# A change to a kernel

A Trainium2 kernel in Tile. Each change is traced through the code before it is run; then its result is given, and at the end why.

## The inputs

From the reference program:

~~~python
D_MODEL = 1024
BATCH = 1
SEQ = 512
DEPTH = 1
CHUNK = 64
CONV_WIDTH = D_MODEL // 2
CONV_GROUPS = 8
CONV_K = 3
ATTN_HEADS = 8
HEAD_DIM = 64
ATTN_WIDTH = ATTN_HEADS * HEAD_DIM
N_BRANCH = 2
Q_BLOCK = 128
FFN_HIDDEN = 2816
FFN_CONV_K = 3
EPS = 1e-6
IN_SPLITS = (CONV_WIDTH, CONV_WIDTH, CONV_WIDTH, ATTN_WIDTH, ATTN_WIDTH, ATTN_WIDTH, ATTN_HEADS, N_BRANCH * D_MODEL)
IN_WIDTH = sum(IN_SPLITS)
kernel_name = "hybrid_gated_conv_fox_convffn"
_drawn_inputs = setup_inputs
def setup_inputs(seed: int = 0) -> dict:
    key = jax.random.key(seed)
    ks = jax.random.split(key, 16)
    f32 = jnp.float32
    L = DEPTH
    x = jax.random.normal(ks[0], (BATCH, SEQ, D_MODEL), f32)
    norm_mix_g = 1.0 + 0.02 * jax.random.normal(ks[1], (L, D_MODEL), f32)
    w_in = jax.random.normal(ks[2], (L, D_MODEL, IN_WIDTH), f32) * D_MODEL ** -0.5
    b_f = 2.0 + 0.5 * jax.random.normal(ks[3], (L, ATTN_HEADS), f32)
    b_gate = 0.02 * jax.random.normal(ks[4], (L, N_BRANCH * D_MODEL), f32)
    conv_mix_w = jax.random.normal(ks[5], (L, CONV_K, CONV_WIDTH), f32) * CONV_K ** -0.5
    w_out_conv = jax.random.normal(ks[6], (L, CONV_WIDTH, D_MODEL), f32) * CONV_WIDTH ** -0.5
    w_out_attn = jax.random.normal(ks[7], (L, ATTN_WIDTH, D_MODEL), f32) * ATTN_WIDTH ** -0.5
    w_o = jax.random.normal(ks[8], (L, D_MODEL, D_MODEL), f32) * D_MODEL ** -0.5
    norm_ffn_g = 1.0 + 0.02 * jax.random.normal(ks[9], (L, D_MODEL), f32)
    w_up = jax.random.normal(ks[10], (L, D_MODEL, 2 * FFN_HIDDEN), f32) * D_MODEL ** -0.5
    conv_ffn_w = jax.random.normal(ks[11], (L, FFN_CONV_K, 2 * FFN_HIDDEN), f32) * FFN_CONV_K ** -0.5
    w_down = jax.random.normal(ks[12], (L, FFN_HIDDEN, D_MODEL), f32) * FFN_HIDDEN ** -0.5
    norm_f_g = 1.0 + 0.02 * jax.random.normal(ks[13], (D_MODEL,), f32)
    return {"x": x, "norm_mix_g": norm_mix_g, "w_in": w_in, "b_f": b_f, "b_gate": b_gate,
            "conv_mix_w": conv_mix_w, "w_out_conv": w_out_conv, "w_out_attn": w_out_attn,
            "w_o": w_o, "norm_ffn_g": norm_ffn_g, "w_up": w_up, "conv_ffn_w": conv_ffn_w,
            "w_down": w_down, "norm_f_g": norm_f_g}
def setup_inputs(seed=0):
    import zlib
    import numpy as np
    out = dict(_drawn_inputs(seed))
    spreads = {}
    factors = {'norm_mix_g': 2.673, 'b_gate': 8.0, 'norm_ffn_g': 11.562, 'norm_f_g': 7.506}
    for name, (base, spread) in spreads.items():
        noise = np.random.default_rng([zlib.crc32(name.encode()), seed]).standard_normal(out[name].shape)
        drawn = base * np.exp(spread * noise) if base else spread * noise
        out[name] = __import__('jax').numpy.asarray(drawn.astype(out[name].dtype))
    for name, factor in factors.items():
        out[name] = (out[name] * factor).astype(out[name].dtype)
    return out
~~~

## The kernel

This version passes the check below.

~~~python
from contextlib import ExitStack
import concourse.bass as bass
import concourse.tile as tile
from concourse import mybir
from concourse.masks import make_identity
from concourse._compat import with_exitstack
F32 = mybir.dt.float32
F32R = mybir.dt.float32r
AF = mybir.ActivationFunctionType
ALU = mybir.AluOpType
P = 128
D = 1024
S = 512
KB = D // P
NT = S // P
H = 8
HD = 64
CW = 512
FFN = 2816
NP = FFN // P
EPS = 1e-6
NWARM = 8
NPP = 4
NCT = 5
POOL_OUT = (1, 3, 5)
BIG = 1e30
G1, G2, GF, BG, CM, CF, BF = 0, 8, 16, 24, 40, 52, 184
ME, MO = 185, 186
NV = 187
VW = 4 * HD + H
WC = 2 * (S + H)
@with_exitstack
def block_kernel(ctx, tc, xT, vecs, wv, win, wmix, wo, wup, wdn, outT):
    nc = tc.nc
    PSUM = bass.MemoryType.PSUM
    cp = ctx.enter_context(tc.tile_pool(name="cp", bufs=1))
    wp = ctx.enter_context(tc.tile_pool(name="wp", bufs=2))
    ps = ctx.enter_context(tc.tile_pool(name="ps", bufs=1, space=PSUM))
    def bank(i, name):
        return ps.tile([P, S], F32, tag=f"b{i}", name=name)
    def ring(*ids):
        st = [0]
        def f(name):
            st[0] += 1
            return bank(ids[(st[0] - 1) % len(ids)], name)
        return f
    vec = cp.tile([P, NV], F32, tag="vec", name="vec")
    nc.gpsimd.dma_start(vec, vecs)
    def col(i):
        return vec[:, i : i + 1]
    ident = cp.tile([P, P], F32, tag="ident", name="ident")
    make_identity(nc, ident)
    ones = cp.tile([P, P], F32, tag="ones", name="ones")
    nc.vector.memset(ones, 1.0)
    strip = cp.tile([P, S], F32, tag="strip", name="strip")
    nc.gpsimd.memset(strip, 0.0)
    nc.gpsimd.affine_select(
        out=strip[:, 3 * P :],
        in_=strip[:, 3 * P :],
        compare_op=ALU.is_ge,
        fill=BIG,
        base=0,
        pattern=[[-1, P]],
        channel_multiplier=1,
    )
    warm = bank(7, "warm")
    for i in range(NWARM):
        nc.tensor.matmul(warm[:, :P], ones, ones, start=True, stop=True)
    def chunk(src, name, ncol=D):
        raw = wp.tile([P, WC], F32, tag="raw", name=f"raw_{name}", bufs=3)[:, :ncol]
        nc.sync.dma_start(raw, src)
        hi = wp.tile([P, WC], F32R, tag="whi", name=f"whi_{name}", bufs=2)[:, :ncol]
        lo = wp.tile([P, WC], F32R, tag="wlo", name=f"wlo_{name}", bufs=2)[:, :ncol]
        nc.scalar.activation(hi, raw, AF.Copy)
        nc.vector.tensor_sub(lo, raw, hi.bitcast(F32))
        return hi, lo
    def mm3(out, wh, wl, xh, xl, start, stop):
        nc.tensor.matmul(out, wh, xh, start=start, stop=False)
        nc.tensor.matmul(out, wl, xh, start=False, stop=False)
        nc.tensor.matmul(out, wh, xl, start=False, stop=stop)
    ex = cp.tile([P, NT], F32, tag="ex", name="ex")
    nc.gpsimd.memset(ex, -0.5)
    def rstd_of(sums, blocks, bc, bb, name):
        n = len(blocks)
        pc = bank(bc, f"pc_{name}")
        for i, sq in enumerate(sums):
            for t in range(n):
                nc.tensor.matmul(
                    pc[:, t : t + 1], sq[:, t * P : (t + 1) * P], ones[:, 0:1],
                    start=i == 0 and t == 0, stop=i == len(sums) - 1 and t == n - 1,
                )
        ms = cp.tile([P, NT], F32, tag="ms", name=f"ms_{name}", bufs=2)
        nc.vector.tensor_scalar(ms[:, :n], pc[:, :n], 1.0 / D, EPS, op0=ALU.mult, op1=ALU.add)
        rc = cp.tile([P, NT], F32, tag="rc", name=f"rc_{name}", bufs=2)
        nc.gpsimd.tensor_tensor(rc[:, :n], ms[:, :n], ex[:, :n], op=ALU.pow)
        dg = cp.tile([P, NT, P], F32, tag="dg", name=f"dg_{name}")
        for t in range(n):
            nc.vector.tensor_scalar_mul(dg[:, t, :], ident, rc[:, t : t + 1])
        pb = bank(bb, f"pb_{name}")
        nc.tensor.matmul(
            pb[:, : n * P], ones, dg.rearrange("p a b -> p (a b)")[:, : n * P], start=True, stop=True
        )
        return rc, pb
    def rstd_sb(pb, name):
        rb = cp.tile([P, S], F32, tag="rb", name=f"rb_{name}")
        nc.scalar.activation(rb, pb, AF.Copy)
        return rb
    ab = ExitStack()
    abp = ab.enter_context(tc.tile_pool(name="abp", bufs=1))
    xgh = abp.tile([P, KB, S], F32R, tag="xgh", name="xgh")
    xgl = abp.tile([P, KB, S], F32R, tag="xgl", name="xgl")
    oth = abp.tile([P, 4, S], F32R, tag="oth", name="oth")
    otl = abp.tile([P, 4, S], F32R, tag="otl", name="otl")
    ych = abp.tile([P, 4, S], F32R, tag="ych", name="ych")
    ycl = abp.tile([P, 4, S], F32R, tag="ycl", name="ycl")
    at = ExitStack()
    ap = at.enter_context(tc.tile_pool(name="ap", bufs=1, side="right"))
    def ct(name):
        return ap.tile([P, S], F32, tag="ct", name=name, bufs=NCT)
    vh = ap.tile([P, NT, 4, 3, HD], F32R, tag="vh", name="vh")
    vl = ap.tile([P, NT, 4, 3, HD], F32R, tag="vl", name="vl")
    for t in (vh, vl):
        nc.gpsimd.memset(t.bitcast(F32)[:, :, :, 1, :], 0.0)
    ssq = cp.tile([P, S], F32, tag="ssq", name="ssq1")
    pa = [bank(t, f"pa{t}") for t in range(NT)]
    pb_ = [bank(4 + t, f"pb{t}") for t in range(NT // 2)]
    pb = [pb_[t // 2][:, (t % 2) * 4 * HD : (t % 2 + 1) * 4 * HD] for t in range(NT)]
    xs2 = None
    for kb in range(KB):
        if kb % 2 == 0:
            xs2 = ap.tile([P, 2, S], F32, tag="qt" if kb < 4 else "ka", name=f"xs{kb}", bufs=2)
        xs = xs2[:, kb % 2, :]
        nc.sync.dma_start(xs, xT[:, kb, :])
        wh, wl = chunk(wv[kb], f"v{kb}", S + H)
        nc.scalar.activation(xgh[:, kb, :], xs, AF.Copy, scale=col(G1 + kb))
        nc.vector.scalar_tensor_tensor(
            xgl[:, kb, :], xs, col(G1 + kb), xgh.bitcast(F32)[:, kb, :], op0=ALU.mult, op1=ALU.subtract
        )
        if kb == 0:
            nc.scalar.activation(ssq, xs, AF.Square)
        else:
            sq = ap.tile([P, S], F32, tag="pp", name=f"sq{kb}", bufs=NPP)
            nc.scalar.activation(sq, xs, AF.Square)
            nc.gpsimd.tensor_add(ssq, ssq, sq)
        if kb == KB - 1:
            rc1, pb1 = rstd_of([ssq], range(NT), 6, 7, "n1")
            rb1 = rstd_sb(pb1, "n1")
        for t in range(NT):
            ts = slice(t * P, (t + 1) * P)
            xh, xl = xgh[:, kb, ts], xgl[:, kb, ts]
            mm3(pa[t][:, :VW], xh, xl, wh[:, :VW], wl[:, :VW], kb == 0, kb == KB - 1)
            mm3(pb[t], xh, xl, wh[:, VW:], wl[:, VW:], kb == 0 and t % 2 == 0, kb == KB - 1 and t % 2 == 1)
    fr = ap.tile([4 * H, S], F32R, tag="fr", name="fr")
    zn = ap.tile([P, NT, 4, H], F32, tag="zn", name="zn")
    for t in range(NT):
        src = pa[t][:, 4 * HD : VW].unsqueeze(1).to_broadcast([P, 4, H])
        nc.vector.tensor_scalar_mul(zn[:, t], src, rc1[:, t : t + 1])
    pz = bank(6, "pz")
    for t in range(NT):
        nc.tensor.transpose(
            pz[: 4 * H, t * P : (t + 1) * P], zn[:, t].rearrange("p a b -> p (a b)"), ident
        )
    def forget():
        n = 4 * H
        bf, me, mo = vec[:n, BF : BF + 1], vec[:n, ME : ME + 1], vec[:n, MO : MO + 1]
        z, e, o = ct("fz")[:n, :], ct("fe")[:n, :], ct("fo")[:n, :]
        nc.scalar.activation(e, pz[:n, :], AF.Abs, bias=bf)
        nc.scalar.activation(e, e, AF.Exp, scale=-1.0)
        nc.scalar.activation(e, e, AF.Ln, bias=1.0)
        nc.vector.tensor_scalar(z, pz[:n, :], bf, 0.0, op0=ALU.add, op1=ALU.min)
        nc.vector.tensor_sub(z, z, e)
        nc.gpsimd.memset(o, 1.0)
        nc.vector.tensor_tensor_scan(e, o, z, 0.0, op0=ALU.mult, op1=ALU.add)
        hi = ap.tile([n, S], F32R, tag="ct", name="fh", bufs=NCT)
        nc.scalar.activation(hi, e, AF.Copy)
        nc.vector.tensor_sub(e, e, hi.bitcast(F32))
        nc.vector.tensor_scalar_mul(e, e, mo)
        nc.vector.scalar_tensor_tensor(fr, hi.bitcast(F32), me, e, op0=ALU.mult, op1=ALU.add)
    forget()
    for t in range(NT):
        for g, (p, w) in enumerate(((pa[t], 4 * HD), (pb[t], 4 * HD))):
            src = p[:, :w].rearrange("p (a b c) -> p a b c", a=2, b=2)
            for e in range(2):
                pr = slice(2 * g, 2 * g + 2)
                nc.scalar.activation(vh[:, t, pr, 2 * e, :], src[:, :, e, :], AF.Copy, scale=rc1[:, t : t + 1])
                nc.vector.scalar_tensor_tensor(
                    vl[:, t, pr, 2 * e, :], src[:, :, e, :], rc1[:, t : t + 1],
                    vh.bitcast(F32)[:, t, pr, 2 * e, :], op0=ALU.mult, op1=ALU.subtract,
                )
    def proj(idx, name, evac, bank):
        st = {}
        def half(i):
            if i == 0:
                st["w"] = chunk(win[idx], name)
                st["p"] = bank(f"p_{name}")
            wh, wl = st["w"]
            for kb in range(4 * i, 4 * i + 4):
                ks = slice(kb * P, (kb + 1) * P)
                mm3(st["p"], wh[:, ks], wl[:, ks], xgh[:, kb, :], xgl[:, kb, :], kb == 0, kb == KB - 1)
            if i == 1:
                evac(st["p"])
        return [lambda: half(0), lambda: half(1)]
    QB = [ap.tile([P, 2, S], F32R, tag=f"qb{i}", name=f"qb{i}") for i in range(2)]
    KBt = [ap.tile([P, 2, S], F32R, tag=f"kb{i}", name=f"kb{i}") for i in range(2)]
    for t in (*QB, *KBt):
        nc.gpsimd.memset(t.bitcast(F32)[HD : HD + 4, :, :], 1.0)
    QT, KA = {}, {}
    def evac_qk(pr, isq):
        def f(p):
            nm = f"{'q' if isq else 'k'}{pr}"
            t = ct(f"t_{nm}")
            if isq:
                nc.vector.scalar_tensor_tensor(t, p, -(HD ** -0.5), rb1, op0=ALU.mult, op1=ALU.mult)
            else:
                nc.vector.tensor_mul(t, p, rb1)
            hi = ap.tile([P, S], F32R, tag="qkh", name=f"h_{nm}", bufs=1)
            lo = ap.tile([P, S], F32R, tag="qkl", name=f"l_{nm}", bufs=1)
            nc.scalar.activation(hi, t, AF.Copy)
            nc.vector.tensor_sub(lo, t, hi.bitcast(F32))
            a = ap.tile([P, 2, S], F32R, tag="qt" if isq else "ka", name=f"a_{nm}", bufs=2)
            b = (QB if isq else KBt)[pr % 2]
            (QT if isq else KA)[pr] = a
            for e in range(2):
                hs = slice(e * HD, (e + 1) * HD)
                def mv(dst, src):
                    nc.sync.dma_start(dst.bitcast(F32), src.bitcast(F32))
                mv(a[:HD, e, :], hi[hs, :])
                mv(a[HD:, e, :], (lo if isq else hi)[hs, :])
                mv(b[:HD, e, :], (hi if isq else lo)[hs, :])
                h = 2 * pr + e
                f0 = h + (2 * H if isq else 0)
                r = HD + (0 if isq else 2)
                mv(b[r : r + 2, e, :], fr[f0 : f0 + H + 1 : H, :])
        return f
    def taps(u, z, w):
        nc.scalar.activation(u, z, AF.Copy, scale=col(w + 2))
        nc.vector.scalar_tensor_tensor(
            u[:, 1:], z[:, : S - 1], col(w + 1), u[:, 1:], op0=ALU.mult, op1=ALU.add
        )
        nc.vector.scalar_tensor_tensor(
            u[:, 2:], z[:, : S - 2], col(w), u[:, 2:], op0=ALU.mult, op1=ALU.add
        )
    cst = {}
    def evac_cc(i):
        def f(p):
            cst[i] = ct(f"cc{i}")
            nc.vector.tensor_mul(cst[i], p, rb1)
        return f
    def evac_cin(i):
        def f(p):
            z, u = ct(f"z{i}"), ct(f"u{i}")
            nc.vector.tensor_mul(z, p, rb1)
            nc.gpsimd.tensor_mul(z, z, cst[i])
            taps(u, z, CM + 3 * i)
            cst[i] = u
        return f
    def evac_cb(i):
        def f(p):
            y = ct(f"y{i}")
            nc.vector.tensor_mul(y, p, rb1)
            nc.gpsimd.tensor_mul(y, y, cst[i])
            nc.scalar.activation(ych[:, i, :], y, AF.Copy)
            nc.vector.tensor_sub(ycl[:, i, :], y, ych.bitcast(F32)[:, i, :])
        return f
    PT, PA = {}, {}
    def scores(pr, e, qb):
        n = (qb + 1) * P
        nn = max(n, 256)
        qs = slice(qb * P, (qb + 1) * P)
        s = bank_s(f"s{pr}{e}{qb}")
        nc.tensor.matmul(s[:, :nn], QT[pr][:, e, qs], KA[pr][:, e, :nn], start=True, stop=False)
        nc.tensor.matmul(
            s[:, :nn], QB[pr % 2][: HD + 4, e, qs], KBt[pr % 2][: HD + 4, e, :nn], start=False, stop=True
        )
        m = ap.tile([P, 4], F32, tag="m", name=f"m{pr}{e}{qb}", bufs=6)
        nc.vector.tensor_tensor_reduce(
            s[:, :n], s[:, :n], strip[:, S - n :], 1.0, 3.0e38, ALU.add, ALU.min, m[:, 0:1]
        )
        pt = ap.tile([P, S], F32, tag="pp", name=f"pp{pr}{e}{qb}", bufs=NPP)
        nc.scalar.activation(
            pt[:, :n], s[:, :n], AF.Exp, scale=-1.0, bias=m[:, 0:1], accum_out=m[:, 1:2]
        )
        nc.vector.reciprocal(m[:, 2:3], m[:, 1:2])
        nc.gpsimd.tensor_scalar(pt[:, :n], pt[:, :n], m[:, 2:3], 0.0, op0=ALU.mult, op1=ALU.add)
        PA[pr, e, qb] = pt
    def transp(pr, e, qb):
        n = (qb + 1) * P
        half, r = qb // 2, qb % 2
        if r == 0:
            PT[pr, e, half] = [
                ap.tile([P, 2 * half + 2, 2 * P], F32R, tag=f"pt{x}{half}", name=f"pt{x}{pr}{e}{half}", bufs=2) for x in "hl"
            ]
        th, tl = PT[pr, e, half]
        pt = PA.pop((pr, e, qb))
        tp = bank_t(f"tp{pr}{e}{qb}")
        for kb in range(qb + 1):
            ks = slice(kb * P, (kb + 1) * P)
            nc.tensor.transpose(tp[:, ks], pt[:, ks], ident)
        rs = slice(r * P, (r + 1) * P)
        src = tp[:, :n].rearrange("p (a b) -> p a b", b=P)
        nc.scalar.activation(th[:, : qb + 1, rs], src, AF.Copy)
        nc.vector.tensor_sub(tl[:, : qb + 1, rs], src, th.bitcast(F32)[:, : qb + 1, rs])
    def attend(pr, half):
        o = bank(7, f"o{pr}{half}")
        nk = 2 * half + 2
        for e in range(2):
            th, tl = PT.pop((pr, e, half))
            for kb in range(nk):
                cs = slice(P, 2 * P) if kb == nk - 1 else slice(0, 2 * P)
                wh = vh[:, kb, pr, e : e + 2, :].rearrange("p a b -> p (a b)")
                wl = vl[:, kb, pr, e : e + 2, :].rearrange("p a b -> p (a b)")
                mm3(
                    o[:, cs], wh, wl, th[:, kb, cs], tl[:, kb, cs],
                    e == 0 and kb == 0, e == 1 and kb == nk - 1,
                )
        hs = slice(half * 2 * P, (half + 1) * 2 * P)
        nc.scalar.activation(oth[:, pr, hs], o[:, : 2 * P], AF.Copy)
        nc.vector.tensor_sub(otl[:, pr, hs], o[:, : 2 * P], oth.bitcast(F32)[:, pr, hs])
    def run_all(fs):
        for f in fs:
            f()
    first = ring(7, 0, 1, 2)
    run_all(proj(12, "q0", evac_qk(0, True), first))
    run_all(proj(16, "k0", evac_qk(0, False), first))
    run_all(proj(13, "q1", evac_qk(1, True), first))
    run_all(proj(17, "k1", evac_qk(1, False), first))
    acc, bank_s, bank_t = ring(0, 1, 2), ring(3, 4), ring(5, 6)
    def conv(i):
        return (
            proj(4 + i, f"cc{i}", evac_cc(i), acc)
            + proj(8 + i, f"cin{i}", evac_cin(i), acc)
            + proj(i, f"cb{i}", evac_cb(i), acc)
        )
    def qk(pr):
        return proj(12 + pr, f"q{pr}", evac_qk(pr, True), acc) + proj(16 + pr, f"k{pr}", evac_qk(pr, False), acc)
    fill = conv(0) + qk(2) + conv(1) + qk(3) + conv(2) + conv(3)
    units = [(pr, e, qb) for pr in range(4) for hf in range(2) for qb in (2 * hf, 2 * hf + 1) for e in range(2)]
    LT, LA = 3, 5
    for i in range(max(len(units) + LA, len(fill))):
        if i < len(units):
            scores(*units[i])
        if i < len(fill):
            fill[i]()
        if 0 <= i - LT < len(units):
            transp(*units[i - LT])
        if 0 <= i - LA < len(units):
            pr, e, qb = units[i - LA]
            if e == 1 and qb % 2 == 1:
                attend(pr, qb // 2)
    at.close()
    acc = ring(*range(8))
    xp = ctx.enter_context(tc.tile_pool(name="xp", bufs=1, side="right"))
    x1 = xp.tile([P, KB, S], F32, tag="x1", name="x1")
    x1h = xp.tile([P, KB, S], F32R, tag="x1h", name="x1h")
    x1l = xp.tile([P, KB, S], F32R, tag="x1l", name="x1l")
    mg = ExitStack()
    mp = mg.enter_context(tc.tile_pool(name="mp", bufs=1))
    mh = mp.tile([P, KB, S], F32R, tag="mh", name="mh")
    ml = mp.tile([P, KB, S], F32R, tag="ml", name="ml")
    def mt(name):
        return mp.tile([P, S], F32, tag="mt", name=name, bufs=6)
    def evac_gate(idx, dst):
        def f(p):
            g = mt(f"g{idx}")
            nc.vector.tensor_mul(g, p, rb1)
            nc.scalar.activation(g, g, AF.Sigmoid, bias=col(BG + idx))
            dst.append(g)
        return f
    for j in range(KB):
        gs = []
        run_all(proj(20 + j, f"ga{j}", evac_gate(j, gs), acc))
        run_all(proj(28 + j, f"gb{j}", evac_gate(8 + j, gs), acc))
        wh, wl = chunk(wmix[j], f"mix{j}")
        yc, ya = acc(f"yc{j}"), acc(f"ya{j}")
        for pp, hh, ll, o in ((yc, ych, ycl, 0), (ya, oth, otl, 4)):
            for k in range(4):
                ks = slice((o + k) * P, (o + k + 1) * P)
                mm3(pp, wh[:, ks], wl[:, ks], hh[:, k, :], ll[:, k, :], k == 0, k == 3)
        a, b = gs
        nc.vector.tensor_mul(a, a, yc)
        nc.vector.tensor_mul(b, b, ya)
        nc.gpsimd.tensor_add(a, a, b)
        nc.scalar.activation(mh[:, j, :], a, AF.Copy)
        nc.vector.tensor_sub(ml[:, j, :], a, mh.bitcast(F32)[:, j, :])
    ssq2 = cp.tile([P, S], F32, tag="ssq", name="ssq2", bufs=1)
    def square_into(ssq, x, first, pool, name):
        if first:
            nc.scalar.activation(ssq, x, AF.Square)
        else:
            sq = pool.tile([P, S], F32, tag="sq", name=name, bufs=2)
            nc.scalar.activation(sq, x, AF.Square)
            nc.gpsimd.tensor_add(ssq, ssq, sq)
    def lead(srcs, names, xh, xl):
        w = [chunk(s, n) for s, n in zip(srcs, names)]
        p = [acc(f"p_{n}") for n in names]
        for kbs in (range(KB - 1), (KB - 1,)):
            for (wh, wl), q in zip(w, p):
                for kb in kbs:
                    ks = slice(kb * P, (kb + 1) * P)
                    mm3(q, wh[:, ks], wl[:, ks], xh[:, kb, :], xl[:, kb, :], kb == 0, kb == KB - 1)
        return p
    def block(src, name, xh, xl):
        wh, wl = chunk(src, name)
        q = acc(f"p_{name}")
        for kb in range(KB):
            ks = slice(kb * P, (kb + 1) * P)
            mm3(q, wh[:, ks], wl[:, ks], xh[:, kb, :], xl[:, kb, :], kb == 0, kb == KB - 1)
        return q
    po = None
    for j in range(KB):
        if j == 0:
            po = lead([wo[0], wo[1]], ["wo0", "wo1"], mh, ml)
        p = po[j] if j < 2 else block(wo[j], f"wo{j}", mh, ml)
        xr = mt(f"xr{j}")
        nc.sync.dma_start(xr, xT[:, j, :])
        nc.vector.tensor_add(x1[:, j, :], p, xr)
        nc.scalar.activation(x1h[:, j, :], x1[:, j, :], AF.Copy, scale=col(G2 + j))
        nc.vector.scalar_tensor_tensor(
            x1l[:, j, :], x1[:, j, :], col(G2 + j), x1h.bitcast(F32)[:, j, :],
            op0=ALU.mult, op1=ALU.subtract,
        )
        square_into(ssq2, x1[:, j, :], j == 0, mp, f"sq2_{j}")
    mg.close()
    ab.close()
    fp = ctx.enter_context(tc.tile_pool(name="fp", bufs=1))
    gh = fp.tile([P, NP, S], F32R, tag="gh", name="gh")
    gl = fp.tile([P, NP, S], F32R, tag="gl", name="gl")
    rb2 = None
    for j in range(NP):
        uu = []
        if j == 0:
            pu = lead([wup[0], wup[1]], ["up00", "up01"], x1h, x1l)
            _, pb2 = rstd_of([ssq2], range(NT), 6, 7, "n2")
            rb2 = rstd_sb(pb2, "n2")
            acc = ring(0, 1, 2, 3, 4, 5, 6, 7)
        for s_ in range(2):
            p = pu[s_] if j == 0 else block(wup[2 * j + s_], f"up{j}{s_}", x1h, x1l)
            z = fp.tile([P, S], F32, tag="fz", name=f"fz{j}{s_}", bufs=3)
            nc.vector.tensor_mul(z, p, rb2)
            u = fp.tile([P, S], F32, tag="fu", name=f"fu{j}{s_}", bufs=4)
            taps(u, z, CF + 3 * (2 * j + s_))
            uu.append(u)
        a, b = uu
        nc.scalar.activation(a, a, AF.Silu)
        nc.gpsimd.tensor_mul(a, a, b)
        nc.scalar.activation(gh[:, j, :], a, AF.Copy)
        nc.vector.tensor_sub(gl[:, j, :], a, gh.bitcast(F32)[:, j, :])
    ssq3 = cp.tile([P, S], F32, tag="ssq", name="ssq3")
    def down(j, c):
        k0 = 8 * c
        nk = min(8, NP - k0)
        wh, wl = chunk(wdn[j, :, k0 * P : (k0 + nk) * P], f"dn{j}{c}", nk * P)
        def f(p, ts):
            for k in range(nk):
                ks = slice(k * P, (k + 1) * P)
                kb = k0 + k
                mm3(p, wh[:, ks], wl[:, ks], gh[:, kb, ts], gl[:, kb, ts], kb == 0, kb == NP - 1)
        return f
    full = slice(0, S)
    for j in range(KB - 1):
        p = bank(j % 4, f"pd{j}")
        for c in range(3):
            down(j, c)(p, full)
        nc.vector.tensor_add(x1[:, j, :], p, x1[:, j, :])
        square_into(ssq3, x1[:, j, :], j == 0, fp, f"sq3_{j}")
        nc.scalar.activation(x1[:, j, :], x1[:, j, :], AF.Copy, scale=col(GF + j))
    j = KB - 1
    halves = [slice(0, S // 2), slice(S // 2, S)]
    ph = [bank(3, "pdA")[:, : S // 2], bank(4, "pdB")[:, : S // 2]]
    def finish(i):
        hs = halves[i]
        x7 = x1[:, j, hs]
        nc.vector.tensor_add(x7, ph[i], x7)
        sq = fp.tile([P, S], F32, tag="sq", name=f"sq3_7{i}", bufs=2)[:, : S // 2]
        nc.scalar.activation(sq, x7, AF.Square)
        _, pb = rstd_of([ssq3[:, hs], sq], range(2), 5 + i, 0 + i, f"n3{i}")
        pb = pb[:, : S // 2]
        nc.scalar.activation(x7, x7, AF.Copy, scale=col(GF + j))
        rb = fp.tile([P, S // 2], F32, tag="rb3", name=f"rb3{i}")
        nc.scalar.activation(rb, pb, AF.Copy)
        for g in range(4):
            for m in (2 * g, 2 * g + 1):
                if m in POOL_OUT:
                    nc.gpsimd.tensor_mul(x1[:, m, hs], x1[:, m, hs], rb)
                else:
                    nc.vector.tensor_mul(x1[:, m, hs], x1[:, m, hs], pb)
            eng = nc.sync if g % 2 == 0 else nc.scalar
            eng.dma_start(outT[:, 2 * g : 2 * g + 2, hs], x1[:, 2 * g : 2 * g + 2, hs])
    d0 = down(j, 0)
    for i in range(2):
        d0(ph[i], halves[i])
    d12 = [down(j, c) for c in (1, 2)]
    for i in range(2):
        for d in d12:
            d(ph[i], halves[i])
        finish(i)
_INS = ["xT", "vecs", "wv", "win", "wmix", "wo", "wup", "wdn"]
_OUTS = [((P, KB, S), "float32")]
def _layout(i):
    import numpy as np
    i = {k: np.asarray(v) for k, v in i.items()}
    f = np.float32
    def cols(v):
        return v.reshape(-1, P).T
    def taps(w):
        return w.reshape(3, -1, P).transpose(2, 1, 0)
    def blocks(w):
        k, n = w.shape
        return w.reshape(k // P, P, n // P, P).transpose(2, 1, 0, 3).reshape(n // P, P, k)
    x = i["x"][0]
    wi = i["w_in"][0]
    vecs = np.zeros((P, NV), f)
    vecs[:, G1 : G1 + 8] = cols(i["norm_mix_g"][0])
    vecs[:, G2 : G2 + 8] = cols(i["norm_ffn_g"][0])
    vecs[:, GF : GF + 8] = cols(i["norm_f_g"])
    vecs[:, BG : BG + 16] = cols(i["b_gate"][0])
    vecs[:, CM : CM + 12] = taps(i["conv_mix_w"][0]).reshape(P, 12)
    cf = taps(i["conv_ffn_w"][0])
    cf = np.stack([cf[:, :NP], cf[:, NP:]], axis=2)
    vecs[:, CF : CF + 132] = cf.reshape(P, 132)
    for g, (me, mo) in enumerate(((1, 0), (0, 1), (-1, 0), (0, -1))):
        vecs[g * H : (g + 1) * H, BF] = i["b_f"][0]
        vecs[g * H : (g + 1) * H, ME] = me
        vecs[g * H : (g + 1) * H, MO] = mo
    wqk = wi[:, 3 * CW : 3 * CW + 2 * S]
    wvv = wi[:, 3 * CW + 2 * S : 3 * CW + 3 * S]
    o = 3 * CW + 3 * S
    wf = wi[:, o : o + H]
    win = np.concatenate([blocks(wi[:, : 3 * CW]), blocks(wqk), blocks(wi[:, o + H :])])
    wv = np.concatenate([wvv[:, : 4 * HD], wf, wvv[:, 4 * HD :]], axis=1).reshape(KB, P, S + H)
    wmix = np.concatenate([i["w_out_conv"][0], i["w_out_attn"][0]], axis=0)
    wup = blocks(i["w_up"][0])
    wup = np.stack([wup[:NP], wup[NP:]], axis=1).reshape(2 * NP, P, D)
    return {
        "xT": x.T.reshape(KB, P, S).transpose(1, 0, 2),
        "vecs": vecs,
        "wv": wv,
        "win": win,
        "wmix": blocks(wmix),
        "wo": blocks(i["w_o"][0]),
        "wup": wup,
        "wdn": blocks(i["w_down"][0]),
    }
def kernel(**inputs):
    import numpy as _np
    import concourse.bacc as _bacc
    import concourse.tile as _tile
    from concourse import mybir as _mybir
    from concourse.bass_utils import run_bass_kernel_spmd as _run
    laid = _layout(inputs)
    nc = _bacc.Bacc("TRN2", target_bir_lowering=False, num_devices=1)
    arrays, args = {}, []
    for name in _INS:
        a = _np.ascontiguousarray(laid[name])
        arrays[f"in_{name}_dram"] = a
        args.append(nc.dram_tensor(f"in_{name}_dram", a.shape, _mybir.dt.from_np(a.dtype), kind="ExternalInput").ap())
    for i, (shape, dtype) in enumerate(_OUTS):
        dt = _mybir.dt.from_np(_np.dtype(dtype))
        args.append(nc.dram_tensor(f"out_{i}_dram", shape, dt, kind="ExternalOutput").ap())
    with _tile.TileContext(nc) as tc:
        block_kernel(tc, *args)
    r = _run(nc, [arrays], core_ids=[0])
    got = r.results[0]["out_0_dram"]
    return _np.ascontiguousarray(got.transpose(1, 0, 2).reshape(D, S).T).reshape(1, S, D)
~~~

## The check

Each version is built for the chip and then run in the instruction-level simulator with its race detector on. The run must end, and the outputs must be finite and agree with the reference within bounds. A version can fail by a data race, a semaphore race, a deadlock, NaN or inf, wrong values, a read of memory that it has not written, or a refusal by the build. The simulator fills memory that was never written with NaN and refuses most reads of bytes that still belong to an earlier tile. Tile gives a tile its slot at its first write; tiles of one tag take their slots in the order in which the code first writes them, while other ready work may be reordered; a deadlock over slots is found when the kernel is built.

## Change 1, to the kernel above

~~~diff
--- before.py
+++ after.py
@@ -19,7 +19,8 @@
 FFN = 2816
 NP = FFN // P
 EPS = 1e-6
-NWARM = 8
+PIN = True
+NWARM = 10
 NPP = 4
 NCT = 5
 POOL_OUT = (1, 3, 5)
@@ -36,6 +37,8 @@
     cp = ctx.enter_context(tc.tile_pool(name="cp", bufs=1))
     wp = ctx.enter_context(tc.tile_pool(name="wp", bufs=2))
     ps = ctx.enter_context(tc.tile_pool(name="ps", bufs=1, space=PSUM))
+    def keep(ins):
+        return tc.keep_in_program_order(ins) if PIN else ins
     def bank(i, name):
         return ps.tile([P, S], F32, tag=f"b{i}", name=name)
     def ring(*ids):
@@ -63,32 +66,36 @@
         pattern=[[-1, P]],
         channel_multiplier=1,
     )
+    tbl = cp.tile([P, 1], F32, tag="tbl", name="tbl")
+    nc.scalar.activation(tbl, ones[:, :1], AF.Exp)
     warm = bank(7, "warm")
     for i in range(NWARM):
-        nc.tensor.matmul(warm[:, :P], ones, ones, start=True, stop=True)
-    def chunk(src, name, ncol=D):
+        keep(nc.tensor.matmul(warm[:, :P], ones, ones, start=True, stop=True))
+    def chunk(src, name, ncol=D, dve=False):
         raw = wp.tile([P, WC], F32, tag="raw", name=f"raw_{name}", bufs=3)[:, :ncol]
         nc.sync.dma_start(raw, src)
         hi = wp.tile([P, WC], F32R, tag="whi", name=f"whi_{name}", bufs=2)[:, :ncol]
         lo = wp.tile([P, WC], F32R, tag="wlo", name=f"wlo_{name}", bufs=2)[:, :ncol]
-        nc.scalar.activation(hi, raw, AF.Copy)
+        if dve:
+            nc.vector.tensor_copy(hi, raw)
+        else:
+            nc.scalar.activation(hi, raw, AF.Copy)
         nc.vector.tensor_sub(lo, raw, hi.bitcast(F32))
         return hi, lo
     def mm3(out, wh, wl, xh, xl, start, stop):
-        nc.tensor.matmul(out, wh, xh, start=start, stop=False)
-        nc.tensor.matmul(out, wl, xh, start=False, stop=False)
-        nc.tensor.matmul(out, wh, xl, start=False, stop=stop)
+        keep(nc.tensor.matmul(out, wh, xh, start=start, stop=False))
+        keep(nc.tensor.matmul(out, wl, xh, start=False, stop=False))
+        keep(nc.tensor.matmul(out, wh, xl, start=False, stop=stop))
     ex = cp.tile([P, NT], F32, tag="ex", name="ex")
     nc.gpsimd.memset(ex, -0.5)
-    def rstd_of(sums, blocks, bc, bb, name):
-        n = len(blocks)
+    def rstd_col(sums, n, bc, name):
         pc = bank(bc, f"pc_{name}")
         for i, sq in enumerate(sums):
             for t in range(n):
-                nc.tensor.matmul(
+                keep(nc.tensor.matmul(
                     pc[:, t : t + 1], sq[:, t * P : (t + 1) * P], ones[:, 0:1],
                     start=i == 0 and t == 0, stop=i == len(sums) - 1 and t == n - 1,
-                )
+                ))
         ms = cp.tile([P, NT], F32, tag="ms", name=f"ms_{name}", bufs=2)
         nc.vector.tensor_scalar(ms[:, :n], pc[:, :n], 1.0 / D, EPS, op0=ALU.mult, op1=ALU.add)
         rc = cp.tile([P, NT], F32, tag="rc", name=f"rc_{name}", bufs=2)
@@ -96,11 +103,13 @@
         dg = cp.tile([P, NT, P], F32, tag="dg", name=f"dg_{name}")
         for t in range(n):
             nc.vector.tensor_scalar_mul(dg[:, t, :], ident, rc[:, t : t + 1])
+        return rc, dg
+    def rstd_bc(dg, n, bb, name):
         pb = bank(bb, f"pb_{name}")
-        nc.tensor.matmul(
+        keep(nc.tensor.matmul(
             pb[:, : n * P], ones, dg.rearrange("p a b -> p (a b)")[:, : n * P], start=True, stop=True
-        )
-        return rc, pb
+        ))
+        return pb
     def rstd_sb(pb, name):
         rb = cp.tile([P, S], F32, tag="rb", name=f"rb_{name}")
         nc.scalar.activation(rb, pb, AF.Copy)
@@ -131,7 +140,7 @@
             xs2 = ap.tile([P, 2, S], F32, tag="qt" if kb < 4 else "ka", name=f"xs{kb}", bufs=2)
         xs = xs2[:, kb % 2, :]
         nc.sync.dma_start(xs, xT[:, kb, :])
-        wh, wl = chunk(wv[kb], f"v{kb}", S + H)
+        wh, wl = chunk(wv[kb], f"v{kb}", S + H, kb == 0)
         nc.scalar.activation(xgh[:, kb, :], xs, AF.Copy, scale=col(G1 + kb))
         nc.vector.scalar_tensor_tensor(
             xgl[:, kb, :], xs, col(G1 + kb), xgh.bitcast(F32)[:, kb, :], op0=ALU.mult, op1=ALU.subtract
@@ -142,51 +151,13 @@
             sq = ap.tile([P, S], F32, tag="pp", name=f"sq{kb}", bufs=NPP)
             nc.scalar.activation(sq, xs, AF.Square)
             nc.gpsimd.tensor_add(ssq, ssq, sq)
-        if kb == KB - 1:
-            rc1, pb1 = rstd_of([ssq], range(NT), 6, 7, "n1")
-            rb1 = rstd_sb(pb1, "n1")
         for t in range(NT):
             ts = slice(t * P, (t + 1) * P)
             xh, xl = xgh[:, kb, ts], xgl[:, kb, ts]
             mm3(pa[t][:, :VW], xh, xl, wh[:, :VW], wl[:, :VW], kb == 0, kb == KB - 1)
             mm3(pb[t], xh, xl, wh[:, VW:], wl[:, VW:], kb == 0 and t % 2 == 0, kb == KB - 1 and t % 2 == 1)
-    fr = ap.tile([4 * H, S], F32R, tag="fr", name="fr")
-    zn = ap.tile([P, NT, 4, H], F32, tag="zn", name="zn")
-    for t in range(NT):
-        src = pa[t][:, 4 * HD : VW].unsqueeze(1).to_broadcast([P, 4, H])
-        nc.vector.tensor_scalar_mul(zn[:, t], src, rc1[:, t : t + 1])
-    pz = bank(6, "pz")
-    for t in range(NT):
-        nc.tensor.transpose(
-            pz[: 4 * H, t * P : (t + 1) * P], zn[:, t].rearrange("p a b -> p (a b)"), ident
-        )
-    def forget():
-        n = 4 * H
-        bf, me, mo = vec[:n, BF : BF + 1], vec[:n, ME : ME + 1], vec[:n, MO : MO + 1]
-        z, e, o = ct("fz")[:n, :], ct("fe")[:n, :], ct("fo")[:n, :]
-        nc.scalar.activation(e, pz[:n, :], AF.Abs, bias=bf)
-        nc.scalar.activation(e, e, AF.Exp, scale=-1.0)
-        nc.scalar.activation(e, e, AF.Ln, bias=1.0)
-        nc.vector.tensor_scalar(z, pz[:n, :], bf, 0.0, op0=ALU.add, op1=ALU.min)
-        nc.vector.tensor_sub(z, z, e)
-        nc.gpsimd.memset(o, 1.0)
-        nc.vector.tensor_tensor_scan(e, o, z, 0.0, op0=ALU.mult, op1=ALU.add)
-        hi = ap.tile([n, S], F32R, tag="ct", name="fh", bufs=NCT)
-        nc.scalar.activation(hi, e, AF.Copy)
-        nc.vector.tensor_sub(e, e, hi.bitcast(F32))
-        nc.vector.tensor_scalar_mul(e, e, mo)
-        nc.vector.scalar_tensor_tensor(fr, hi.bitcast(F32), me, e, op0=ALU.mult, op1=ALU.add)
-    forget()
-    for t in range(NT):
-        for g, (p, w) in enumerate(((pa[t], 4 * HD), (pb[t], 4 * HD))):
-            src = p[:, :w].rearrange("p (a b c) -> p a b c", a=2, b=2)
-            for e in range(2):
-                pr = slice(2 * g, 2 * g + 2)
-                nc.scalar.activation(vh[:, t, pr, 2 * e, :], src[:, :, e, :], AF.Copy, scale=rc1[:, t : t + 1])
-                nc.vector.scalar_tensor_tensor(
-                    vl[:, t, pr, 2 * e, :], src[:, :, e, :], rc1[:, t : t + 1],
-                    vh.bitcast(F32)[:, t, pr, 2 * e, :], op0=ALU.mult, op1=ALU.subtract,
-                )
+            if (kb, t) == (KB - 1, 0):
+                rc1, dg1 = rstd_col([ssq], NT, 6, "n1")
     def proj(idx, name, evac, bank):
         st = {}
         def half(i):
@@ -268,10 +239,10 @@
         nn = max(n, 256)
         qs = slice(qb * P, (qb + 1) * P)
         s = bank_s(f"s{pr}{e}{qb}")
-        nc.tensor.matmul(s[:, :nn], QT[pr][:, e, qs], KA[pr][:, e, :nn], start=True, stop=False)
-        nc.tensor.matmul(
+        keep(nc.tensor.matmul(s[:, :nn], QT[pr][:, e, qs], KA[pr][:, e, :nn], start=True, stop=False))
+        keep(nc.tensor.matmul(
             s[:, :nn], QB[pr % 2][: HD + 4, e, qs], KBt[pr % 2][: HD + 4, e, :nn], start=False, stop=True
-        )
+        ))
         m = ap.tile([P, 4], F32, tag="m", name=f"m{pr}{e}{qb}", bufs=6)
         nc.vector.tensor_tensor_reduce(
             s[:, :n], s[:, :n], strip[:, S - n :], 1.0, 3.0e38, ALU.add, ALU.min, m[:, 0:1]
@@ -295,7 +266,7 @@
         tp = bank_t(f"tp{pr}{e}{qb}")
         for kb in range(qb + 1):
             ks = slice(kb * P, (kb + 1) * P)
-            nc.tensor.transpose(tp[:, ks], pt[:, ks], ident)
+            keep(nc.tensor.transpose(tp[:, ks], pt[:, ks], ident))
         rs = slice(r * P, (r + 1) * P)
         src = tp[:, :n].rearrange("p (a b) -> p a b", b=P)
         nc.scalar.activation(th[:, : qb + 1, rs], src, AF.Copy)
@@ -319,11 +290,50 @@
     def run_all(fs):
         for f in fs:
             f()
-    first = ring(7, 0, 1, 2)
-    run_all(proj(12, "q0", evac_qk(0, True), first))
-    run_all(proj(16, "k0", evac_qk(0, False), first))
-    run_all(proj(13, "q1", evac_qk(1, True), first))
-    run_all(proj(17, "k1", evac_qk(1, False), first))
+    fr = ap.tile([4 * H, S], F32R, tag="fr", name="fr")
+    zn = ap.tile([P, NT, 4, H], F32, tag="zn", name="zn")
+    for t in range(NT):
+        src = pa[t][:, 4 * HD : VW].unsqueeze(1).to_broadcast([P, 4, H])
+        nc.vector.tensor_scalar_mul(zn[:, t], src, rc1[:, t : t + 1])
+    def forget():
+        n = 4 * H
+        bf, me, mo = vec[:n, BF : BF + 1], vec[:n, ME : ME + 1], vec[:n, MO : MO + 1]
+        z, e, o = ct("fz")[:n, :], ct("fe")[:n, :], ct("fo")[:n, :]
+        nc.scalar.activation(e, pz[:n, :], AF.Abs, bias=bf)
+        nc.scalar.activation(e, e, AF.Exp, scale=-1.0)
+        nc.scalar.activation(e, e, AF.Ln, bias=1.0)
+        nc.vector.tensor_scalar(z, pz[:n, :], bf, 0.0, op0=ALU.add, op1=ALU.min)
+        nc.vector.tensor_sub(z, z, e)
+        nc.gpsimd.memset(o, 1.0)
+        nc.vector.tensor_tensor_scan(e, o, z, 0.0, op0=ALU.mult, op1=ALU.add)
+        hi = ap.tile([n, S], F32R, tag="ct", name="fh", bufs=NCT)
+        nc.scalar.activation(hi, e, AF.Copy)
+        nc.vector.tensor_sub(e, e, hi.bitcast(F32))
+        nc.vector.tensor_scalar_mul(e, e, mo)
+        nc.vector.scalar_tensor_tensor(fr, hi.bitcast(F32), me, e, op0=ALU.mult, op1=ALU.add)
+    for t in range(NT):
+        for g, (p, w) in enumerate(((pa[t], 4 * HD), (pb[t], 4 * HD))):
+            src = p[:, :w].rearrange("p (a b c) -> p a b c", a=2, b=2)
+            for e in range(2):
+                pr = slice(2 * g, 2 * g + 2)
+                nc.scalar.activation(vh[:, t, pr, 2 * e, :], src[:, :, e, :], AF.Copy, scale=rc1[:, t : t + 1])
+                nc.vector.scalar_tensor_tensor(
+                    vl[:, t, pr, 2 * e, :], src[:, :, e, :], rc1[:, t : t + 1],
+                    vh.bitcast(F32)[:, t, pr, 2 * e, :], op0=ALU.mult, op1=ALU.subtract,
+                )
+    f0, f1 = proj(12, "q0", evac_qk(0, True), ring(7))
+    f0()
+    rb1 = rstd_sb(rstd_bc(dg1, NT, 6, "n1"), "n1")
+    f1()
+    run_all(proj(16, "k0", evac_qk(0, False), ring(6)))
+    pz = bank(7, "pz")
+    for t in range(NT):
+        keep(nc.tensor.transpose(
+            pz[: 4 * H, t * P : (t + 1) * P], zn[:, t].rearrange("p a b -> p (a b)"), ident
+        ))
+    forget()
+    run_all(proj(13, "q1", evac_qk(1, True), ring(0)))
+    run_all(proj(17, "k1", evac_qk(1, False), ring(1)))
     acc, bank_s, bank_t = ring(0, 1, 2), ring(3, 4), ring(5, 6)
     def conv(i):
         return (
@@ -390,14 +400,21 @@
             sq = pool.tile([P, S], F32, tag="sq", name=name, bufs=2)
             nc.scalar.activation(sq, x, AF.Square)
             nc.gpsimd.tensor_add(ssq, ssq, sq)
-    def lead(srcs, names, xh, xl):
+    def lead(srcs, names, xh, xl, mid=None, late=None):
         w = [chunk(s, n) for s, n in zip(srcs, names)]
         p = [acc(f"p_{n}") for n in names]
-        for kbs in (range(KB - 1), (KB - 1,)):
-            for (wh, wl), q in zip(w, p):
-                for kb in kbs:
-                    ks = slice(kb * P, (kb + 1) * P)
-                    mm3(q, wh[:, ks], wl[:, ks], xh[:, kb, :], xl[:, kb, :], kb == 0, kb == KB - 1)
+        def part(i, kbs):
+            for kb in kbs:
+                ks = slice(kb * P, (kb + 1) * P)
+                mm3(p[i], w[i][0][:, ks], w[i][1][:, ks], xh[:, kb, :], xl[:, kb, :], kb == 0, kb == KB - 1)
+        part(0, range(KB - 1))
+        if mid is not None:
+            mid()
+        part(1, range(4))
+        part(0, (KB - 1,))
+        part(1, range(4, KB))
+        if late is not None:
+            late()
         return p
     def block(src, name, xh, xl):
         wh, wl = chunk(src, name)
@@ -429,10 +446,13 @@
     for j in range(NP):
         uu = []
         if j == 0:
-            pu = lead([wup[0], wup[1]], ["up00", "up01"], x1h, x1l)
-            _, pb2 = rstd_of([ssq2], range(NT), 6, 7, "n2")
-            rb2 = rstd_sb(pb2, "n2")
-            acc = ring(0, 1, 2, 3, 4, 5, 6, 7)
+            nrm = {}
+            def mid():
+                nrm["c"] = rstd_col([ssq2], NT, 6, "n2")
+            def late():
+                nrm["b"] = rstd_sb(rstd_bc(nrm["c"][1], NT, 7, "n2"), "n2")
+            pu = lead([wup[0], wup[1]], ["up00", "up01"], x1h, x1l, mid, late)
+            rb2 = nrm["b"]
         for s_ in range(2):
             p = pu[s_] if j == 0 else block(wup[2 * j + s_], f"up{j}{s_}", x1h, x1l)
             z = fp.tile([P, S], F32, tag="fz", name=f"fz{j}{s_}", bufs=3)
@@ -473,8 +493,8 @@
         nc.vector.tensor_add(x7, ph[i], x7)
         sq = fp.tile([P, S], F32, tag="sq", name=f"sq3_7{i}", bufs=2)[:, : S // 2]
         nc.scalar.activation(sq, x7, AF.Square)
-        _, pb = rstd_of([ssq3[:, hs], sq], range(2), 5 + i, 0 + i, f"n3{i}")
-        pb = pb[:, : S // 2]
+        _, dg = rstd_col([ssq3[:, hs], sq], 2, 5 + i, f"n3{i}")
+        pb = rstd_bc(dg, 2, 0 + i, f"n3{i}")[:, : S // 2]
         nc.scalar.activation(x7, x7, AF.Copy, scale=col(GF + j))
         rb = fp.tile([P, S // 2], F32, tag="rb3", name=f"rb3{i}")
         nc.scalar.activation(rb, pb, AF.Copy)
~~~

### Trace

1. The diff in order.
   - Constants: `PIN = True`, `NWARM` 8 to 10.
   - `keep` wraps TensorE instructions in `tc.keep_in_program_order`.
   - New `tbl` [128,1] in `cp`, written by an Exp on `ones[:, :1]`. The warm matmuls are wrapped.
   - `chunk` gains `dve`; with it, `hi` is written by VectorE. `mm3` is wrapped.
   - `rstd_of` splits into `rstd_col` (bank `bc`, `ms`, `rc`, `dg`) and `rstd_bc` (bank `bb`).
   - The `kb` loop uses the `dve` path at kb 0, and calls `rstd_col` into bank 6 after t = 0 of kb = 7.
   - `fr`, `zn`, `pz`, `forget` and the `vh`/`vl` evacuations move below `run_all`. `q0`, `k0`, `q1`, `k1` take banks 7, 6, 0, 1, and `pz` moves to bank 7.
   - `scores` and `transp` are wrapped.
   - `lead` gains `mid` and `late` and a new interleave. The FFN start passes them and no longer resets `acc`.
   - `finish` uses the two split helpers.

2. `tbl`: `nc.scalar.activation(tbl, ones[:, :1], AF.Exp)` reads `ones`, which `nc.vector.memset(ones, 1.0)` writes above it. Nothing reads `tbl` afterwards; it is 4 bytes per partition. The ten warm matmuls each have `start=True, stop=True` on `warm[:, :P]`, so the extra two only overwrite. This closes.

3. `chunk` with `dve=True`: `nc.vector.tensor_copy(hi, raw)` writes an SBUF float32r tile from SBUF fp32. `raw` is filled by the DMA first, and `lo` is still `raw - hi`. VectorE may read and write SBUF, and it writes every one of the S + H = 520 columns that the matmuls read. This closes.

4. Is `rstd_col` at (7, 0) fed in time? At kb = 7, `nc.gpsimd.tensor_add(ssq, ssq, sq)` is traced before the `t` loop, so `ssq` holds all eight squares. The pinned order puts four column matmuls between t = 0 and t = 1. They need only `ssq` and `ones`, neither of which waits for a later matmul. In bank 6, `start` is true only for t = 0 and `stop` only for t = 3. The four columns are disjoint, so bits cleared by the first start let columns 1 to 3 overwrite, as the Trainium skill's PSUM page describes. `dg1` is then read once by `rstd_bc`. No fault here.

5. Bank order around the first projections:
   - Bank 7: `warm`, then `p_q0`, then `pz`.
   - Bank 6: `pc_n1`, then `pb_n1`, then `p_k0`.
   - Banks 0 and 1: `pa[0]`, `pa[1]`, then `p_q1`, `p_k1`.

   `pb_n1` needs `pc_n1` released, and `ms` reads it on VectorE without any later matmul. `rb1` reads `pb_n1` before `p_k0`. `pa[0]` and `pa[1]` are released by `zn`, `vh` and `vl`, all traced before the projections. `rb1` is bound between `f0()` and `f1()`, so the closure has a value when `evac_qk` runs. The bank chain has no cycle by itself.

6. What does the `q0` evacuation read? In `proj`, `half` ends `if i == 1: evac(st["p"])`, so the evacuation is traced inside `f1()`, not deferred. That evacuation contains `mv(b[r : r + 2, e, :], fr[f0 : f0 + H + 1 : H, :])`.
   - For `q0`: pr = 0, e = 0 gives h = 0, f0 = 16, r = 64. The DMA reads `fr` rows 16 and 24 into `QB[0]` rows 64 and 65. e = 1 gives rows 17 and 25.
   - For `k0`: rows 0 and 8, then 1 and 9, go to `KBt[0]` rows 66 and 67.

   The remaining question is who writes those rows before that.

7. Writers of `fr`: the only one is the last line of `forget`, `nc.vector.scalar_tensor_tensor(fr, hi.bitcast(F32), me, e, op0=ALU.mult, op1=ALU.add)`. The new order of calls is `f0()`, `rstd_sb(rstd_bc(...))`, `f1()`, `run_all(proj(16, "k0", ...))`, `pz` and its transposes, then `forget()`. The line `fr = ap.tile([4 * H, S], ...)` stands earlier, but only creates the tile, and no memset touches it. Before the change, `forget()` stood ahead of every projection. So four `fr` DMAs, two for `q0` and two for `k0`, are traced before any write of `fr`.

8. Could scheduling place the write first? Dependencies are taken from the traced access history. A read followed by a write gives a write-after-read edge, so `forget`'s final instruction waits for these DMAs rather than the reverse. Tile gives the slot at the first write, and at this read there has been none. `pz` adds a further tie: its transposes use bank 7, which needs `p_q0` evacuated, so `forget` sits behind the `q0` evacuation anyway. No schedule fills `fr` before the `q0` reads. `q1` and `k1` (pr = 1) are traced after `forget()` and read written rows, as do `q2` onwards.

9. What would those rows become? `QB[0]` and `KBt[0]` rows 64 to 67 were set to 1.0 by the `gpsimd.memset`, but rows 64:66 and 66:68 respectively are then overwritten from the unwritten `fr`. `scores` for pr = 0 uses `QB[0][: HD + 4]`, so unwritten data would reach the logits. The simulator meets the DMA's own read before that; NaN in the scores would be a later symptom.

10. `lead` with `mid`/`late`: `part(0, 0..6)`, the `n2` column matmuls, `part(1, 0..3)`, `part(0, 7)`, `part(1, 4..7)`, then the broadcast. Each accumulator starts at kb 0 and stops at kb 7 in its own bank. `ssq2` is complete from the `wo` loop. Counting `acc`: 32 calls in the gate loop, 8 for `wo`, so `up00` and `up01` take banks 0 and 1; 6 and 7 serve `n2`, and `up10` takes 2. The dropped reset therefore only shifts the rotation.

11. `finish`: i = 0 uses banks 5 and 0, i = 1 uses 6 and 1, while `pdA` and `pdB` hold 3 and 4. `dg` of 2 blocks feeds `rstd_bc(dg, 2, ...)`, covering 256 columns, matching the `S // 2` slice. These are the numbers of the old call.

12. Weighing: the splits, the bank rotation and the `dve` copy close. The early DMAs from `fr` do not; they precede its only write on every schedule. The forecast is a refused read of never-written memory at the `q0` evacuation, with NaN as the less likely form and a build stop on an unplaced tile also possible.

Verdict before the run: it reads memory that it has not written, or goes out of bounds (chance of passing: 3 in 100).

### Result

The version read memory that it had not written, or went out of bounds.

~~~text
RuntimeError: Attempt to read data for sbuf tensor fr_428 (id: 63) accessed memory that's uninitialized
~~~

## Trying a fix

Steps 6 to 8 already found this fault: `fr_428` is the tile `fr`, and the uninitialized read is a DMA of the `q0` or `k0` evacuation, traced before `forget()`. A repair must place those four DMAs behind `forget()`; deferring only them keeps the new projection order.

~~~diff
--- before.py
+++ after.py
@@ -177,4 +177,5 @@
         nc.gpsimd.memset(t.bitcast(F32)[HD : HD + 4, :, :], 1.0)
     QT, KA = {}, {}
+    pend = []
     def evac_qk(pr, isq):
         def f(p):
@@ -202,5 +203,10 @@
                 f0 = h + (2 * H if isq else 0)
                 r = HD + (0 if isq else 2)
-                mv(b[r : r + 2, e, :], fr[f0 : f0 + H + 1 : H, :])
+                def put(r=r, e=e, f0=f0):
+                    mv(b[r : r + 2, e, :], fr[f0 : f0 + H + 1 : H, :])
+                if pr == 0:
+                    pend.append(put)
+                else:
+                    put()
         return f
     def taps(u, z, w):
@@ -333,4 +339,5 @@
         ))
     forget()
+    run_all(pend)
     run_all(proj(13, "q1", evac_qk(1, True), ring(0)))
     run_all(proj(17, "k1", evac_qk(1, False), ring(1)))
~~~

The four pair 0 copies are traced after the only write of `fr` and before any `scores`, so each waits for written rows and replaces the 1.0 rows in `QB[0]` and `KBt[0]`. Default arguments freeze `r`, `e` and `f0`; `b` belongs to its own evacuation call. No tile or byte is added. The bank 7 chain still runs forward, since `p_q0` no longer involves `fr`. The residual risk is a later fault in the pinned order or in `lead` that the early stop hid. Chance of passing: 90 in 100.

The patched version passed the check.

The patched version passes, so the stop at `fr` is gone and nothing hidden stopped it; it was not run on a chip. The patch cures the fault and gives up only tracing pair 0's four copies in their evacuations. No other place needs it: `q1` and later come after `forget()`. One correction: "`p_q0` no longer involves `fr`" is inaccurate. The only reader of `p_q0`, the `scalar_tensor_tensor` into `t`, never used `fr`.

## Why change 1 failed

The deciding rule is that a read traced before a tile's only write is not fed by it; Tile makes the write wait for the read. It comes from the code and the message. Before the change, `forget()` preceded every projection.

A chip would be harmed, by the code (not run): rows 64 and 65 of `QB[0]` and 66 and 67 of `KBt[0]` would carry other bytes than the forget sums into pair 0's scores.

The trace in hindsight. Steps 6 and 7 and the write-after-read edge of step 8 decided it, and they hold. The further tie in step 8 is overstated: bank 7 puts `forget()` behind the `scalar_tensor_tensor` that reads `p_q0`, not behind the copies from `fr`; the write-after-read edge alone orders those. The recount agrees: f0 is 16, 17, 0 and 1; the `acc` calls are 32 plus 8, so `up00` and `up01` take banks 0 and 1. The result settles the doubt in step 12, "a build stop on an unplaced tile also possible": the program built, and the simulator refused the read. The closed suspicions on `tbl`, the `dve` copy, the bank order, `lead` and `finish` fit the pass of the patched version, which keeps those lines. No step rested on left-out lines.

To carry over. When a block that produces a tile is moved below calls that take closures, list every closure that reads the tile and find where it is actually called, here inside `half(1)`; each such read must still follow, in traced order, a write of the bytes that it reads.
